# A change to a kernel

A Trainium2 kernel in Tile for eight cores. Each change is traced through the code before it is run; then its result is given, and at the end why.

## The inputs

From the reference program:

~~~python
D_MODEL = 1024
BATCH = 1
SEQ = 512
DEPTH = 2
N_MIXERS = 2
CHUNK = 128
GMLP_WIDTH = 2 * D_MODEL
GMLP_GROUPS = 8
GMLP_GROUP_DIM = GMLP_WIDTH // GMLP_GROUPS
FOX_HEAD_DIM = 64
FOX_HEADS = D_MODEL // FOX_HEAD_DIM
FOX_WIDTH = FOX_HEADS * FOX_HEAD_DIM
Q_BLOCK = 128
D_FF = 4 * D_MODEL
N_GMLP = (DEPTH + 1) // 2
N_FOX = DEPTH // 2
RMS_EPS = 1e-6
LN_EPS = 1e-5
kernel_name = "hybrid_gmlp_fox_sqrelu_trunk"
_drawn_inputs = setup_float32
def setup_float32(seed: int = 0) -> dict:
    key = jax.random.key(0)
    ks = jax.random.split(key, 20)
    f32 = jnp.float32
    D, E, G, W, H, Dh = D_MODEL, GMLP_WIDTH, GMLP_GROUPS, FOX_WIDTH, FOX_HEADS, FOX_HEAD_DIM
    nrm = lambda k, shape, s: jax.random.normal(k, shape, f32) * s
    x = nrm(ks[0], (BATCH, SEQ, D), 1.0)
    gmlp_w_in = nrm(ks[1], (N_GMLP, D, 2 * E), D ** -0.5)
    gmlp_ln_g = 1.0 + nrm(ks[2], (N_GMLP, E), 0.02)
    gmlp_ln_b = nrm(ks[3], (N_GMLP, E), 0.02)
    gmlp_w_s = nrm(ks[4], (N_GMLP, G, CHUNK, CHUNK), CHUNK ** -0.5)
    gmlp_b_s = 1.0 + nrm(ks[5], (N_GMLP, G, CHUNK), 0.1)
    gmlp_w_out = nrm(ks[6], (N_GMLP, E, D), E ** -0.5)
    fox_w_in = nrm(ks[7], (N_FOX, D, 4 * W + H), D ** -0.5)
    fox_b_f = jnp.linspace(0.0, 4.0, H, dtype=f32)[None, :] + nrm(ks[8], (N_FOX, H), 0.1)
    fox_q_g = 1.0 + nrm(ks[9], (N_FOX, Dh), 0.02)
    fox_k_g = 1.0 + nrm(ks[10], (N_FOX, Dh), 0.02)
    fox_w_out = nrm(ks[11], (N_FOX, W, D), W ** -0.5)
    mix_norm_g = 1.0 + nrm(ks[12], (DEPTH, D), 0.02)
    mlp_norm_g = 1.0 + nrm(ks[13], (DEPTH, D), 0.02)
    mlp_w1 = nrm(ks[14], (DEPTH, D, D_FF), D ** -0.5)
    mlp_w2 = nrm(ks[15], (DEPTH, D_FF, D), D_FF ** -0.5)
    return {"x": x, "gmlp_w_in": gmlp_w_in, "gmlp_ln_g": gmlp_ln_g, "gmlp_ln_b": gmlp_ln_b,
            "gmlp_w_s": gmlp_w_s, "gmlp_b_s": gmlp_b_s, "gmlp_w_out": gmlp_w_out,
            "fox_w_in": fox_w_in, "fox_b_f": fox_b_f, "fox_q_g": fox_q_g, "fox_k_g": fox_k_g,
            "fox_w_out": fox_w_out, "mix_norm_g": mix_norm_g, "mlp_norm_g": mlp_norm_g,
            "mlp_w1": mlp_w1, "mlp_w2": mlp_w2}
def setup_float32(seed=0):
    import zlib
    import numpy as np
    out = dict(_drawn_inputs(seed))
    spreads = {}
    factors = {'gmlp_ln_g': 6.803,
     'gmlp_ln_b': 7.147,
     'fox_q_g': 8.0,
     'fox_k_g': 8.0,
     'mix_norm_g': 3.215}
    for name, (base, spread) in spreads.items():
        noise = np.random.default_rng([zlib.crc32(name.encode()), seed]).standard_normal(out[name].shape)
        drawn = base * np.exp(spread * noise) if base else spread * noise
        out[name] = __import__('jax').numpy.asarray(drawn.astype(out[name].dtype))
    for name, factor in factors.items():
        out[name] = (out[name] * factor).astype(out[name].dtype)
    return out
def setup_inputs():
    return {k: jnp.asarray(v).astype(jnp.bfloat16) for k, v in setup_float32(0).items()}
~~~

## The kernel

This version passes the check below.

~~~python
from concourse import bass, mybir
BF = mybir.dt.bfloat16
F32 = mybir.dt.float32
ALU = mybir.AluOpType
ACTF = mybir.ActivationFunctionType
AX = mybir.AxisListType
GROUPS = [list(range(8))]
NCH = 4
I32 = mybir.dt.int32
ALL8 = ("core_a", "core_b", "hbm")
def input_shard_spec():
    return {
        "gmlp_ln_g": (None, ALL8),
        "gmlp_ln_b": (None, ALL8),
        "gmlp_w_s": (None, ALL8, None, None),
        "gmlp_b_s": (None, ALL8, None),
        "gmlp_w_out": (None, ALL8, None),
        "fox_b_f": (None, ALL8),
        "fox_w_out": (None, ALL8, None),
        "mlp_w1": (None, None, ALL8),
        "mlp_w2": (None, ALL8, None),
    }
ORDER = (
    "A.0.1 Aq.1.0 A.1.1 Aq.0.0 Ax.0.0 Ax.1.0 B.0.0 CSP.0.0 A.2.1 Aq.2.0 Lg.0.0 Aq.3.0 B.1.0 A.3.0 Ax.2.0 "
    "Ax.3.0 L1a.0.0 C1.0.0 B.2.0 C1b.0.0 L1b.0.0 CST.0.0 C1.1.0 C1b.1.0 B.3.0 KW.9.1 L2a.0.0 KW.5.1 "
    "TB.0.0 C2.0.0 L2b.0.0 C2.1.0 C3.0.0 C3.1.0 C1.2.0 C1b.2.0 C1.3.0 C4.0.2 C2.2.0 C1b.3.0 C4.1.2 C2.3.0 "
    "C3.2.0 C3.3.0 R0.0.0 C4.2.2 R0.1.1 C4.3.0 S0.0.1 R0.2.1 LFa.0.0 M1.0.0 M1.1.0 M2.0.2 S0.1.1 S0.2.1 "
    "LFb.0.0 R1.0.3 M1.2.0 FWa.0.1 M2.1.2 S1.0.2 LFo.0.0 R0.3.0 FWb.0.0 Fm.0.1 M2.2.2 R1.1.3 F1a.0.1 "
    "F1.0.0 F1b.0.1 Fb.0.0 Fv.0.1 S1.1.2 Fq.0.0 R1.2.3 Fm.1.1 M1.3.0 KW.0.0 F1.1.0 F1a.1.0 F1b.1.1 "
    "L3a.0.0 Fd.0.0 Fb.1.0 Fv.1.1 Fd.1.0 Fq.1.0 M2.3.2 S0.3.0 S1.2.1 KW.7.0 KW.3.0 F2.0.1 Fe.0.0 F2.1.1 "
    "Fe.1.0 L3b.0.0 F30.0.0 F31.0.0 F30.1.0 R1.3.1 Fm.2.1 F4.0.2 Fr0.0.0 Fr1.0.0 Fr0.1.0 F1a.2.0 Frr.0.0 "
    "F31.1.0 F5.0.0 S1.3.2 W3a.0.3 F1.2.0 KW.1.0 F1b.2.1 Fm.3.1 KW.2.0 L4a.0.0 Fb.2.0 Fq.2.0 F1.3.0 "
    "F1a.3.0 L4b.0.0 Fd.2.0 Fr1.1.0 F1b.3.1 Fv.2.1 Fv.3.1 F6.0.0 Fq.3.0 Fb.3.0 Fe.2.0 Frr.1.0 KW.6.0 "
    "F2.2.0 Fd.3.0 F7.0.2 F4.1.3 F2.3.1 F30.2.0 F31.2.0 Fr0.2.0 Fr1.2.0 Fe.3.0 Frr.2.0 F5.1.0 F30.3.0 "
    "F31.3.0 KW.4.0 F6.1.1 R2.0.0 Fr1.3.0 F4.2.3 F7.1.1 F5.2.0 Fr0.3.0 Frr.3.0 F4.3.3 F6.2.1 W3b.0.1 "
    "S2.0.0 F5.3.0 R2.1.2 F7.2.0 F6.3.1 Nq.0.1 N1.0.0 S2.1.2 R2.2.3 Nr.0.0 Nq.1.1 F7.3.2 KW.8.0 N1.1.0 "
    "N2.0.2 R2.3.3 S2.2.2 Nr.2.0 Nr.1.0 R3.0.2 Nq.2.1 N2.1.2 S2.3.2 N1.2.0 R3.1.2 N1.3.0 Nq.3.1 OUT.0.0 "
    "N2.2.1 N2a.3.1 OUT.1.0 Nr.3.0 N2b.3.1 R3.2.1 R3a.3.1 R3b.3.0 OUT.2.0 OUTa.3.0 OUTb.3.0 "
)
def kernel(tc, ins, outs):
    nc = tc.nc
    V, S, G, PE, SY = nc.vector, nc.scalar, nc.gpsimd, nc.tensor, nc.sync
    out = outs[0]
    with (
        tc.sbuf_pool(name="w", bufs=1) as wp,
        tc.sbuf_pool(name="rx", bufs=1) as rp,
        tc.sbuf_pool(name="act", bufs=2) as ap_,
        tc.psum_pool(name="pa", bufs=1) as pa,
        tc.psum_pool(name="pb", bufs=1) as pb,
        tc.manual_schedule(),
    ):
        uid = [0]
        ring = [0, 0]
        def one(shape, dt, name):
            return wp.tile(shape, dt, name=name)
        def psa(shape, dt=F32):
            uid[0] += 1
            ring[0] += 1
            return pa.tile(shape, dt, name=f"pa{uid[0]}", tag=f"a{ring[0] % 4}")
        def psb(shape, dt=F32):
            uid[0] += 1
            ring[1] += 1
            return pb.tile(shape, dt, name=f"pb{uid[0]}", tag=f"b{ring[1] % 4}")
        def tmp(shape, dt, tag, bufs=2):
            uid[0] += 1
            return ap_.tile(shape, dt, name=f"{tag}{uid[0]}", tag=tag, bufs=bufs)
        mm = PE.matmul
        SYNC = mybir.DependencyInfo(mybir.DependencyClass.Sync, mybir.DependencyReason.DATA)
        xt = [one([128, 1024], BF, f"xt{c}") for c in range(NCH)]
        rows = one([128, 128], BF, "rows")
        warm = one([128, 2], F32, "warm")
        onesm = one([128, 128], BF, "onesm")
        V.memset(warm[:], 0.0)
        V.memset(onesm[:], 1.0 / 1024)
        gin = one([128, 8, 512], BF, "gin")
        gin_src = ins["gmlp_w_in"][0].rearrange("(k p) f -> p k f", p=128)
        SY.dma_start(out=xt[0][:], in_=ins["x"][0, 0:128, :])
        SY.dma_start(out=rows[0:16, :], in_=ins["mix_norm_g"].rearrange("i (k p) -> (i k) p", p=128))
        S.activation(warm[:, 1:2], warm[:, 0:1], ACTF.Gelu_apprx_tanh)
        SY.dma_start(out=xt[1][:], in_=ins["x"][0, 128:256, :])
        sp_pid = SY.partition_id()
        ac_pid = S.partition_id()
        for k0, n, eng, pid in ((4, 4, S, ac_pid), (0, 4, SY, sp_pid)):
            ks = slice(k0, k0 + n)
            for j in range(2):
                eng.dma_start(out=gin[:, ks, 256 * j : 256 * j + 256], in_=gin_src[:, ks, bass.ds(pid * 256 + 2048 * j, 256)])
        SY.dma_start(out=xt[2][:], in_=ins["x"][0, 256:384, :])
        SY.dma_start(out=xt[3][:], in_=ins["x"][0, 384:512, :])
        ws_raw = one([128, 128], BF, "ws_raw")
        SY.dma_start(out=ws_raw[:], in_=ins["gmlp_w_s"][0, 0])
        lng = one([128, 256], BF, "lng")
        lnb = one([128, 256], BF, "lnb")
        SY.dma_start(out=lng[:], in_=ins["gmlp_ln_g"][0].partition_broadcast(128))
        SY.dma_start(out=lnb[:], in_=ins["gmlp_ln_b"][0].partition_broadcast(128))
        SY.dma_start(out=rows[34:35, :], in_=ins["gmlp_b_s"][0])
        SY.dma_start(out=rows[16:32, :], in_=ins["mlp_norm_g"].rearrange("i (k p) -> (i k) p", p=128))
        for r, g in ((32, "fox_q_g"), (33, "fox_k_g")):
            SY.dma_start(out=rows[r : r + 1, :].rearrange("o (h d) -> o h d", h=2), in_=ins[g][0:1, :].unsqueeze(1).to_broadcast([1, 2, 64]))
        gout = one([128, 2, 1024], BF, "gout")
        gout_src = ins["gmlp_w_out"][0].rearrange("(k p) f -> p k f", p=128)
        w1 = [one([128, 8, 512], BF, f"w1_{i}") for i in range(2)]
        w2 = [one([128, 4, 1024], BF, f"w2_{i}") for i in range(2)]
        fw = one([128, 8, 514], BF, "fw")
        fout = one([128, 1024], BF, "fout")
        bf_bc = one([128, 2], BF, "bf_bc")
        fsrc = ins["fox_w_in"][0].rearrange("(k p) f -> p k f", p=128)
        last = {}
        def act(*args, **kw):
            last["act"] = S.activation(*args, **kw)
            return last["act"]
        def ld(o, i):
            d = SY.dma_start(out=o, in_=i)
            if "act" in last:
                tc.add_manual_dep(d.ins, last["act"].ins.name, SYNC, reason="pace the weight loads")
        def load_gout(c):
            for q in range(2):
                ld(gout[:, q], gout_src[:, q])
        def load_w1(i, h):
            sa = ins["mlp_w1"][i].rearrange("(k p) f -> p k f", p=128)
            for q in (2 * h, 2 * h + 1):
                ld(w1[i][:, 2 * q : 2 * q + 2, :], sa[:, 2 * q : 2 * q + 2, :])
        def load_w2(i, h):
            sb = ins["mlp_w2"][i].rearrange("(k p) f -> p k f", p=128)
            for q in (2 * h, 2 * h + 1):
                ld(w2[i][:, q], sb[:, q])
        def load_fw(h):
            if h == 0:
                ld(fw[:, :, 256:258], fsrc[:, :, bass.ds(sp_pid * 2 + 4096, 2)])
            ks = slice(4 * h, 4 * h + 4)
            for j in range(4):
                ld(fw[:, ks, 128 * j + j // 2 * 2 : 128 * j + j // 2 * 2 + 128], fsrc[:, ks, bass.ds(sp_pid * 128 + 1024 * j, 128)])
        def load_fo(c):
            ld(bf_bc[:], ins["fox_b_f"][0].partition_broadcast(128))
            ld(fout[:], ins["fox_w_out"][0])
        loads = dict(
            Lg=load_gout,
            L1a=lambda c: load_w1(0, 0),
            L1b=lambda c: load_w1(0, 1),
            L2a=lambda c: load_w2(0, 0),
            L2b=lambda c: load_w2(0, 1),
            LFa=lambda c: load_fw(0),
            LFb=lambda c: load_fw(1),
            LFo=load_fo,
            L3a=lambda c: load_w1(1, 0),
            L3b=lambda c: load_w1(1, 1),
            L4a=lambda c: load_w2(1, 0),
            L4b=lambda c: load_w2(1, 1),
        )
        ident = one([128, 128], BF, "ident")
        identf = one([128, 128], F32, "identf")
        trif = one([128, 128], BF, "trif")
        cmask = one([128, 128], BF, "cmask")
        mhalf = one([128, 8], F32, "mhalf")
        wsm = one([128, 128], BF, "wsm")
        qT = [one([128, 128], BF, f"qT{c}") for c in range(NCH)]
        G.memset(ident[:], 0.0)
        G.affine_select(out=ident[:], in_=ident[:], pattern=[[-1, 128]], compare_op=ALU.not_equal, fill=1.0, base=0, channel_multiplier=1)
        V.memset(trif[:], -1.0)
        V.memset(cmask[:], 0.0)
        V.memset(mhalf[:], -0.5)
        eps = one([128, 1], F32, "eps")
        V.memset(eps[:], 1e-6)
        V.tensor_copy(identf[:], ident[:])
        G.affine_select(out=trif[:], in_=trif[:], pattern=[[1, 128]], compare_op=ALU.is_ge, fill=0.0, base=0, channel_multiplier=-1)
        G.affine_select(out=cmask[:], in_=cmask[:], pattern=[[-1, 128]], compare_op=ALU.is_ge, fill=-1e30, base=0, channel_multiplier=1)
        dv_pid = V.partition_id()
        def keep_warm(n):
            spin = psa([128, 128])
            for _ in range(n):
                PE.matmul(spin[:], onesm[:], onesm[:], start=True, stop=True)
        keep_warm(24)
        cols = one([128, 40], F32, "cols")
        gmix0 = cols[:, 0:8]
        gmix1 = cols[:, 8:16]
        gmlp0 = cols[:, 16:24]
        gmlp1 = cols[:, 24:32]
        qg, kg, bs = cols[:, 32:33], cols[:, 33:34], cols[:, 34:35]
        def bc(ap2, shape):
            return ap2.unsqueeze(2).to_broadcast(shape)
        def bcm(ap2, shape):
            return ap2.unsqueeze(1).to_broadcast(shape)
        rs = {}
        ag = {}
        for s in range(4):
            for c in range(NCH):
                if (s, c) != (3, NCH - 1):
                    rs[s, c] = rp.tile([128, 8, 128], BF, name=f"rs{s}_{c}")
                    ag[s, c] = rp.tile([128, 1024], BF, name=f"ag{s}_{c}")
        rsh = [rp.tile([128, 8, 64], BF, name=f"rsh{q}") for q in range(2)]
        agh = [rp.tile([128, 8, 64], BF, name=f"agh{q}") for q in range(2)]
        st = [rp.tile([128, 8, 6], F32, name=f"st{c}") for c in range(NCH)]
        mr = {(s, c): rp.tile([128, 128], F32, name=f"mr{s}_{c}") for s in (1, 2) for c in range(NCH)}
        souts = [t[:] for t in (*rs.values(), *ag.values(), *st, *mr.values(), *rsh, *agh)]
        nsem = 34 + 3 * NCH
        xo = [one([128, 8, 16], F32, f"xo{c}") for c in range(NCH)]
        z = [one([128, 512], BF, f"z{c}") for c in range(NCH)]
        vt = [one([128, 128], BF, f"vt{c}") for c in range(NCH)]
        kT = one([128, 512], BF, "kT")
        cbn = one([128, 2, 512], F32, "cbn")
        wsT = one([128, 128], BF, "wsT")
        with tc.collective(replica_groups=GROUPS, shared_outs=souts, sems=nsem) as cc:
            sems = iter(cc.sems)
            def bcast(dst, src, pat, kind):
                sem = next(sems)
                inc = cc.remote_dma_broadcast_einops(dst, src, remote_sem=sem, **{kind: pat})
                cc.wait_inc(sem, inc, acquire=[dst])
            live = {}
            def cp(eng, o, i, scale=None):
                if eng == "a":
                    act(o, i, ACTF.Copy, **({} if scale is None else {"scale": scale}))
                elif scale is None:
                    V.tensor_copy(o, i)
                else:
                    V.tensor_scalar(o, i, scale, None, ALU.mult)
            PAIR = ("av", "va", "aa", "vv")
            def A(c, v):
                if c == 0:
                    ct = psa([128, 16], BF)
                    PE.transpose(ct[:], rows[0:16, :], ident[0:16, 0:16])
                    V.tensor_copy(cols[:, 0:16], ct[:])
                xps = psa([128, 4, 128], BF), psb([128, 4, 128], BF)
                for k in range(8):
                    PE.transpose(xps[k // 4][:, k % 4, :], xt[c][:, 128 * k : 128 * k + 128], ident[:])
                hT = tmp([128, 8, 128], BF, "hT", 3)
                V.tensor_tensor(hT[:, 0:4], xps[0][:], bc(gmix0[:, 0:4], [128, 4, 128]), ALU.mult)
                if v:
                    V.tensor_tensor(hT[:, 4:8], xps[1][:], bc(gmix0[:, 4:8], [128, 4, 128]), ALU.mult)
                else:
                    for k in range(4):
                        act(hT[:, 4 + k], xps[1][:, k], ACTF.Copy, scale=gmix0[:, 4 + k : 5 + k])
                live["hT", c] = hT, xps
                if c == 0:
                    keep_warm(12)
            def Aq(c, v):
                sq = tmp([128, 8, 128], BF, "snd2", 2)
                rstd = tmp([128, 1], F32, "rstdx", 4)
                act(sq[:].rearrange("p a b -> p (a b)"), xt[c][:], ACTF.Square, scale=1.0 / 32, accum_out=rstd[:])
                V.tensor_scalar(rstd[:], rstd[:], 1e-6, None, ALU.add)
                G.tensor_tensor(rstd[:], rstd[:], mhalf[:, 0:1], ALU.pow)
                live["rstd", c] = rstd
            def Ax(c, v):
                for q in range(2):
                    V.tensor_copy(xo[c][:, 4 * q : 4 * q + 4], live["hT", c][1][q][:, :, bass.ds(dv_pid * 16, 16)])
            def B(c, v):
                hT, rstd = live["hT", c][0], live["rstd", c]
                uv = psa([128, 512])
                for k in (4, 5, 6, 7, 0, 1, 2, 3):
                    mm(uv[:], hT[:, k, :], gin[:, k, :], start=(k == 4), stop=(k == 3))
                act(z[c][:], uv[:], ACTF.Gelu_apprx_tanh, scale=rstd[:])
                bst = tmp([128, 6], F32, "bst", 4)
                V.bn_stats(bst[:], z[c][:, 256:512])
                bcast(st[c][:], bst[:], "R p f -> S p R f", "repeat")
            def CSP(c, v):
                G.affine_select(out=wsm[:], in_=ws_raw[:], pattern=[[-1, 128]], compare_op=ALU.is_ge, fill=0.0, base=0, channel_multiplier=1)
            def CST(c, v):
                ct3 = psa([128, 36], BF)
                PE.transpose(ct3[:, 0:35], rows[0:35, :], ident[0:35, 0:35])
                V.tensor_copy(cols[:, 16:35], ct3[:, 16:35])
                V.tensor_scalar(qg, qg, 0.125, None, ALU.mult)
                wps = psa([128, 128], BF)
                PE.transpose(wps[:], wsm[:], ident[:])
                V.tensor_copy(wsT[:], wps[:])
            def evac_a2a(s, c, pA, pB, v):
                snd = tmp([128, 8, 8, 16], BF, "snd", 3)
                sv = snd[:].rearrange("p s d t -> p d s t")
                cp(PAIR[v][0], sv[:, 0:4], pA[:].rearrange("p d (s t) -> p d s t", s=8))
                cp(PAIR[v][1], sv[:, 4:8], pB[:].rearrange("p d (s t) -> p d s t", s=8))
                bcast(rs[s, c][:], snd[:].rearrange("p s d t -> p s (d t)"), "R p S f -> S p R f", "rearrange")
            def tree(s, c):
                t1 = tmp([128, 4, 128], BF, "t1", 1)
                V.tensor_tensor(t1[:], rs[s, c][:, 0:4], rs[s, c][:, 4:8], ALU.add)
                t2 = tmp([128, 2, 128], BF, "t2", 1)
                V.tensor_tensor(t2[:], t1[:, 0:2], t1[:, 2:4], ALU.add)
                y = tmp([128, 128], F32, "yv")
                V.tensor_tensor(y[:], t2[:, 0], t2[:, 1], ALU.add)
                return y[:]
            def reduce_rs(s, c, v):
                if v:
                    return tree(s, c).rearrange("p (d t) -> p d t", d=8)
                yp = psa([128, 128])
                for r in range(8):
                    mm(yp[:], ident[:], rs[s, c][:, r, :], start=(r == 0), stop=(r == 7))
                return yp[:].rearrange("p (d t) -> p d t", d=8)
            def send_x(s, c, a, b, op=ALU.add):
                h = tmp([128, 16, 8], BF, "h", 4)
                V.tensor_tensor(h[:].rearrange("p t d -> p d t"), a, b, op)
                bcast(ag[s, c][:].rearrange("p (r f) -> p r f", r=8), h[:].rearrange("p t d -> p (t d)"), "R p f -> S p R f", "repeat")
                return h
            def send_ms(s, c, h, v):
                m = tmp([128, 16], F32, "msend", 4)
                if v == 2:
                    ss = psa([128, 16, 8])
                    mm(ss[:], onesm[:], h[:], start=True, stop=True)
                    V.tensor_reduce(m[:], ss[:], AX.X, ALU.add)
                else:
                    ss = psa([128, 16])
                    for k in range(8):
                        mm(ss[:], onesm[:], h[:, :, k], start=(k == 0), stop=(k == 7))
                    cp("av"[v], m[:], ss[:])
                bcast(mr[s, c][:].rearrange("p (r t) -> p r t", r=8), m[:], "R p f -> S p R f", "repeat")
            def mean_sq(s, c, v):
                if v:
                    dst = tmp([128, 1], F32, "mcv", 4)
                    diag = tmp([128, 128], BF, "diag", 1)
                    V.tensor_tensor_reduce(diag[:], mr[s, c][:], identf[:], 1.0, 0.0, ALU.mult, ALU.add, dst[:])
                else:
                    dst = psa([128, 1])
                    mm(dst[:], mr[s, c][0:1, :], identf[0:1, 0:1], start=True, stop=True)
                return dst
            def rhs(s, c, k):
                return ag[s, c][:].rearrange("p (n d) -> p d n", d=8)[:, k]
            def C1(c, v):
                mv = tmp([128, 2], F32, "mv", 4)
                V.bn_aggr(mv[:], st[c][:].rearrange("p r f -> p (r f)"))
                rv = tmp([128, 1], F32, "rv", 4)
                V.tensor_scalar(rv[:], mv[:, 1:2], 1e-5, None, ALU.add)
                G.tensor_tensor(rv[:], rv[:], mhalf[:, 0:1], ALU.pow)
                live["mv", c] = mv, rv
            def C1b(c, v):
                v1 = tmp([128, 256], F32, "v1", 3)
                V.scalar_tensor_tensor(v1[:], z[c][:, 256:512], live["mv", c][0][:, 0:1], lng[:], ALU.subtract, ALU.mult)
                live["v1", c] = v1
            def C2(c, v):
                v1, rv = live["v1", c], live["mv", c][1]
                vn = tmp([128, 256], BF, "vn", 3)
                V.scalar_tensor_tensor(vn[:], v1[:], rv[:], lnb[:], ALU.mult, ALU.add)
                sp = psa([128, 256])
                mm(sp[:], wsT[:], vn[:], start=True, stop=True)
                live["sp", c] = sp
            def C3(c, v):
                o = tmp([128, 256], BF, "o")
                V.scalar_tensor_tensor(o[:], live["sp", c][:], bs, z[c][:, 0:256], ALU.add, ALU.mult)
                ops = psa([128, 2, 128], BF)
                for j in range(2):
                    PE.transpose(ops[:, j, :], o[:, 128 * j : 128 * j + 128], ident[:])
                oT = tmp([128, 2, 128], BF, "oT", 3)
                cp("av"[v], oT[:], ops[:])
                live["oT", c] = oT
            def C4(c, v):
                oT = live["oT", c]
                pp = [psb([128, 4, 128]) for _ in range(2)]
                for d in range(8):
                    for k in range(2):
                        mm(pp[d // 4][:, d % 4, :], gout[:, k, 128 * d : 128 * d + 128], oT[:, k, :], start=(k == 0), stop=(k == 1))
                evac_a2a(0, c, *pp, v)
            def R0(c, v):
                y = reduce_rs(0, c, v)
                V.tensor_tensor(xo[c][:], xo[c][:], y, ALU.add)
                send_x(0, c, xo[c][:], bc(gmlp0, [128, 8, 16]), ALU.mult)
                sq = tmp([128, 8, 16], BF, "sqo", 4)
                act(sq[:], xo[c][:], ACTF.Square)
                live["sq", c] = sq
            def S0(c, v):
                r2 = tmp([128, 16], F32, "r2", 4)
                if v:
                    ss = psa([128, 8, 16])
                    mm(ss[:], onesm[:], live["sq", c][:], start=True, stop=True)
                    V.tensor_reduce(r2[:], ss[:].rearrange("p d t -> p t d"), AX.X, ALU.add)
                    V.tensor_scalar(r2[:], r2[:], 1e-6, None, ALU.add)
                else:
                    ss = psa([128, 16])
                    for k in range(8):
                        mm(ss[:], onesm[:], live["sq", c][:, k, :], start=(k == 0), stop=(k == 7))
                    V.tensor_scalar(r2[:], ss[:], 1e-6, None, ALU.add)
                V.reciprocal(r2[:], r2[:])
                live["r2", c] = r2
            def fold(w, g, q, v):
                for j, eng in enumerate(("vvva", "vvaa", "aaaa", "vvvv")[v]):
                    k = 4 * q + j
                    cp(eng, w[:, k], w[:, k], g[:, k : k + 1])
            def FWb(c, v):
                fold(fw, gmix1, 1, v)
            def m1(s, i, c):
                hp = psa([128, 4, 128])
                for f in range(4):
                    for k in range(8):
                        mm(hp[:, f, :], w1[i][:, k, 128 * f : 128 * f + 128], rhs(s, c, k), start=(k == 0), stop=(k == 7))
                r = tmp([128, 8, 64], BF, "relu", 2)
                act(r[:].rearrange("p a b -> p (a b)"), hp[:].rearrange("p a b -> p (a b)"), ACTF.Relu)
                a = tmp([128, 4, 128], BF, "sqr", 3)
                rv = r[:].rearrange("p a b -> p (a b)")
                V.tensor_tensor(a[:].rearrange("p a b -> p (a b)"), rv, rv, ALU.mult)
                live["a", s, c] = a
            def M1(c, v):
                m1(0, 0, c)
            def N1(c, v):
                m1(2, 1, c)
            def M2(c, v):
                a = live["a", 0, c]
                pp = [psb([128, 4, 128]) for _ in range(2)]
                for d in range(8):
                    for k in range(4):
                        mm(pp[d // 4][:, d % 4, :], w2[0][:, k, 128 * d : 128 * d + 128], a[:, k, :], start=(k == 0), stop=(k == 3))
                evac_a2a(1, c, *pp, v)
            def R1(c, v):
                y = reduce_rs(1, c, v // 2)
                y2 = tmp([128, 8, 16], F32, "y2", 3)
                V.tensor_tensor(y2[:], y, bcm(live["r2", c][:], [128, 8, 16]), ALU.mult)
                h = send_x(1, c, y2[:], xo[c][:])
                square(c, h, v % 2)
                V.tensor_tensor(xo[c][:], xo[c][:], y2[:], ALU.add)
            def square(c, h, v):
                sq = tmp([128, 16, 8], BF, "sqh", 4)
                if v:
                    V.tensor_tensor(sq[:], h[:], h[:], ALU.mult)
                else:
                    act(sq[:], h[:], ACTF.Square)
                live["sqh", c] = sq
            def S1(c, v):
                send_ms(1, c, live["sqh", c], v)
            def S2(c, v):
                send_ms(2, c, live["sqh", c], v)
            def F1(c, v):
                pq = psa([128, 258])
                for k in range(8):
                    mm(pq[:], rhs(1, c, k), fw[:, k, 0:258], start=(k == 0), stop=(k == 7))
                pv = psa([128, 256])
                for k in range(8):
                    mm(pv[:], rhs(1, c, k), fw[:, k, 258:514], start=(k == 0), stop=(k == 7))
                live["pj", c] = pq, pv
            def Fm(c, v):
                live["mc", c] = mean_sq(1, c, v)
            def F1a(c, v):
                mc = live["mc", c]
                rh = tmp([128, 1], F32, "rh", 4)
                eq = tmp([128, 1], F32, "eq", 4)
                if v != 1:
                    V.tensor_scalar(eq[:], mc[:], 1e-6, 1e-12, ALU.mult, ALU.add)
                if v:
                    act(rh[:], mc[:], ACTF.Ln, bias=eps[:])
                    act(rh[:], rh[:], ACTF.Exp, scale=-0.5)
                if v == 1:
                    V.tensor_scalar(eq[:], mc[:], 1e-6, 1e-12, ALU.mult, ALU.add)
                if not v:
                    V.tensor_scalar(rh[:], mc[:], 1e-6, None, ALU.add)
                    G.tensor_tensor(rh[:], rh[:], mhalf[:, 0:1], ALU.pow)
                live["rh", c] = rh, eq
            def F1b(c, v):
                pq = live["pj", c][0]
                rq = tmp([128, 4], F32, "rq", 4)
                for j in range(4):
                    sq = tmp([128, 64], F32, "sqq", 2)
                    act(sq[:], pq[:, 64 * j : 64 * j + 64], ACTF.Square, scale=0.125, accum_out=rq[:, j : j + 1])
                eq = live["rh", c][1]
                if v:
                    act(rq[:], rq[:], ACTF.Ln, bias=eq[:])
                    act(rq[:], rq[:], ACTF.Exp, scale=-0.5)
                else:
                    V.tensor_scalar(rq[:], rq[:], eq[:], None, ALU.add)
                    G.tensor_tensor(rq[:], rq[:], mhalf[:, 0:4], ALU.pow)
                live["rq", c] = rq
            def Fb(c, v):
                u = tmp([128, 2], F32, "u", 4)
                V.scalar_tensor_tensor(u[:], live["pj", c][0][:, 256:258], live["rh", c][0][:], bf_bc[:], ALU.mult, ALU.add)
                e = tmp([128, 2], F32, "e", 4)
                V.scalar_tensor_tensor(e[:], u[:], -1.0, u[:], ALU.mult, ALU.min)
                act(e[:], e[:], ACTF.Exp)
                sp = tmp([128, 2], F32, "sp", 4)
                act(sp[:], e[:], ACTF.Ln, bias=1.0)
                live["u", c] = u, sp
            def Fq(c, v):
                qn = tmp([128, 4, 64], F32, "qn", 2)
                V.tensor_tensor(qn[:], live["pj", c][0][:, 0:256].rearrange("p (j f) -> p j f", j=4), bc(live["rq", c][:], [128, 4, 64]), ALU.mult)
                live["qn", c] = qn
            def Fv(c, v):
                pv, rh = live["pj", c][1], live["rh", c][0][:]
                cp("av"[v], vt[c][:], pv[:, 0:128], rh)
                sg = tmp([128, 128], F32, "sg", 4)
                V.tensor_scalar(sg[:], pv[:, 128:256], rh, -34.0, ALU.mult, ALU.max)
                act(sg[:], sg[:], ACTF.Exp, scale=-1.0)
                live["sg", c] = sg
            def Fd(c, v):
                u, sp = live["u", c]
                hi = tmp([128, 2], BF, "lfhi", 4)
                V.scalar_tensor_tensor(hi[:], u[:], 0.0, sp[:], ALU.min, ALU.subtract)
                lf = tmp([128, 2], F32, "lf", 4)
                V.scalar_tensor_tensor(lf[:], u[:], 0.0, sp[:], ALU.min, ALU.subtract)
                lo = tmp([128, 2], BF, "lflo", 4)
                V.tensor_tensor(lo[:], lf[:], hi[:], ALU.subtract)
                live["lf", c] = hi, lo
            def F2(c, v):
                qn = live["qn", c]
                qkT = [psa([128, 128]) for _ in range(2)]
                for j in range(2):
                    PE.transpose(qkT[j][:], qn[:, 2 * j : 2 * j + 2, :].rearrange("p a b -> p (a b)"), identf[:])
                cp("va"[v], qT[c][:], qkT[0][:], qg)
                cp("av"[v], kT[:, 128 * c : 128 * c + 128], qkT[1][:], kg)
            def Fe(c, v):
                cb = psa([128, 2, 128])
                for h in range(2):
                    for j, lf in enumerate(live["lf", c]):
                        mm(cb[:, h, :], lf[:, h : h + 1].to_broadcast([128, 128]), trif[:], start=(j == 0), stop=(j == 1))
                dst = cbn[:, :, 128 * c : 128 * c + 128]
                if c == 0:
                    V.tensor_copy(dst, cb[:])
                else:
                    V.tensor_tensor(dst, cb[:], cbn[:, :, 128 * c - 1 : 128 * c].to_broadcast([128, 2, 128]), ALU.add)
            def F3(h, c):
                n = 128 * (c + 1)
                sc = psa([128, 512])
                hs = slice(64 * h, 64 * h + 64)
                mm(sc[:, 0:n], qT[c][hs, :], kT[hs, 0:n], start=True, stop=False)
                mm(sc[:, n - 128 : n], ident[:], cmask[:], start=False, stop=True)
                L = tmp([128, 512], F32, "L", 2)
                nm = tmp([128, 1], F32, "nm", 4)
                V.tensor_tensor_reduce(L[:, 0:n], sc[:, 0:n], cbn[:, h, 0:n], -1.0, 3e38, ALU.add, ALU.min, nm[:])
                P = tmp([128, 512], BF, "P", 4)
                rsum = tmp([128, 1], F32, "rsum", 8)
                act(P[:, 0:n], L[:, 0:n], ACTF.Exp, scale=-1.0, bias=nm[:], accum_out=rsum[:])
                live["P", h, c] = P, rsum
            def Fr(h, c, v):
                rsum = live["P", h, c][1]
                hs = slice(64 * h, 64 * h + 64)
                if ("sgr", c) not in live:
                    live["sgr", c] = tmp([128, 128], F32, "sgr", 4)
                act(live["sgr", c][:, hs], live["sg", c][:, hs], ACTF.Ln, scale=rsum[:], bias=rsum[:])
            def Frr(c, v):
                act(live["sgr", c][:], live["sgr", c][:], ACTF.Exp, scale=-1.0)
            def F4(c, v):
                pts = []
                for h in range(2):
                    pt = psa([128, 4, 128], BF)
                    P = live["P", h, c][0]
                    for j in range(c + 1):
                        PE.transpose(pt[:, j, :], P[:, 128 * j : 128 * j + 128], ident[:])
                    PT = tmp([128, 4, 128], BF, "PT", 4)
                    cp(PAIR[v][h], PT[:, 0 : c + 1, :], pt[:, 0 : c + 1, :])
                    pts.append(PT)
                live["PT", c] = pts
            def F5(c, v):
                ot = psa([128, 128])
                og = tmp([128, 128], BF, "og", 3)
                for h in range(2):
                    hs = slice(64 * h, 64 * h + 64)
                    for j in range(c + 1):
                        mm(ot[:, hs], live["PT", c][h][:, j, :], vt[j][:, hs], start=(j == 0), stop=(j == c))
                V.tensor_tensor(og[:], ot[:], live["sgr", c][:], ALU.mult)
                live["og", c] = og
            def F6(c, v):
                ogp = psa([128, 128], BF)
                PE.transpose(ogp[:], live["og", c][:], ident[:])
                ogT = tmp([128, 128], BF, "ogT", 3)
                cp("av"[v], ogT[:], ogp[:])
                live["ogT", c] = ogT
            def F7(c, v):
                pp = [psb([128, 4, 128]) for _ in range(2)]
                for d in range(8):
                    mm(pp[d // 4][:, d % 4, :], fout[:, 128 * d : 128 * d + 128], live["ogT", c][:], start=True, stop=True)
                evac_a2a(2, c, *pp, v)
            def R2(c, v):
                y = reduce_rs(2, c, v // 2)
                square(c, send_x(2, c, y, xo[c][:]), v % 2)
            def Nq(c, v):
                mc = mean_sq(2, c, v)
                r2 = tmp([128, 1], F32, "r2n", 4)
                V.tensor_scalar(r2[:], mc[:], 1e-6, None, ALU.add)
                V.reciprocal(r2[:], r2[:])
                live["r2n", c] = r2
            def Nr(c, v):
                src = ag[2, c][:].rearrange("p (n d) -> p d n", d=8)
                if c < NCH - 1:
                    res = tmp([128, 128], BF, "res", 3)
                    V.tensor_copy(res[:].unsqueeze(1), src[:, bass.ds(dv_pid, 1)])
                    live["res", c] = res
                else:
                    sel = tmp([128, 64], BF, "sel", 1)
                    V.tensor_copy(sel[:], ident[:, bass.ds((dv_pid % 2) * 64, 64)])
                    live["sel"] = sel
                    for q in range(2):
                        res = tmp([128, 128], BF, f"resh{q}", 1)
                        V.tensor_copy(res[:].unsqueeze(1), src[:, bass.ds(dv_pid // 2 + 4 * q, 1)])
                        live["resh", q] = res
            def N2(c, v):
                a, r2 = live["a", 2, c], live["r2n", c]
                snd = tmp([128, 8, 128], BF, "snd2", 2)
                pp = [psb([128, 4, 128]) for _ in range(2)]
                for q in range(2):
                    for k in range(4):
                        mm(pp[q][:], a[:, k, :], w2[1][:, k, 512 * q : 512 * q + 512], start=(k == 0), stop=(k == 3))
                for q in range(2):
                    cp(PAIR[v][q], snd[:, 4 * q : 4 * q + 4], pp[q][:], r2[:])
                bcast(rs[3, c][:], snd[:], "R p S f -> S p R f", "rearrange")
            def R3(c, v):
                yp = psa([128, 128])
                mm(yp[:], live["res", c][:], ident[:], start=True, stop=(v == 2))
                h = tmp([128, 128], BF, "hlast", 2)
                if v == 2:
                    V.tensor_tensor(h[:], tree(3, c), yp[:], ALU.add)
                else:
                    for r in range(8):
                        mm(yp[:], ident[:], rs[3, c][:, r, :], start=False, stop=(r == 7))
                    cp("av"[v], h[:], yp[:])
                bcast(ag[3, c][:].rearrange("p (r f) -> p r f", r=8), h[:], "R p f -> S p R f", "repeat")
            def N2h(q, c, v):
                a, r2 = live["a", 2, c], live["r2n", c]
                snd = tmp([128, 8, 64], BF, "relu", 2)
                pp = [psb([128, 4, 64]) for _ in range(2)]
                for b in range(2):
                    for k in range(4):
                        d0 = 512 * q + 256 * b
                        mm(pp[b][:], a[:, k, :], w2[1][:, k, d0 : d0 + 256], start=(k == 0), stop=(k == 3))
                for b in range(2):
                    cp(PAIR[v][b], snd[:, 4 * b : 4 * b + 4], pp[b][:], r2[:])
                bcast(rsh[q][:], snd[:], "R p S f -> S p R f", "rearrange")
            def R3h(q, c, v):
                yp = psa([128, 64])
                mm(yp[:], live["resh", q][:], live["sel"][:], start=True, stop=False)
                for r in range(8):
                    mm(yp[:], ident[:], rsh[q][:, r, :], start=False, stop=(r == 7))
                h = tmp([128, 64], BF, "hlasth", 2)
                cp("av"[v], h[:], yp[:])
                bcast(agh[q][:], h[:], "R p f -> S p R f", "repeat")
            def OUT(c, v):
                SY.dma_start(out=out[0, 128 * c : 128 * c + 128, :], in_=ag[3, c][:])
            def OUTh(q, c):
                SY.dma_start(out=out[0, 128 * c : 128 * c + 128, 512 * q : 512 * q + 512], in_=agh[q][:].rearrange("p r f -> p (r f)"))
            stages = dict(A=A, Aq=Aq, B=B, C1=C1, C2=C2, C3=C3, C4=C4, R0=R0, S0=S0, M1=M1, M2=M2, R1=R1)
            stages.update(F1=F1, F1a=F1a, F1b=F1b, S1=S1, S2=S2, Fb=Fb, Fq=Fq, Fv=Fv, Fd=Fd, Fm=Fm, Frr=Frr, CSP=CSP, Ax=Ax, C1b=C1b, Nr=Nr, CST=CST, F2=F2, Fe=Fe,  F4=F4, F5=F5, F6=F6, F7=F7)
            stages.update(R2=R2, Nq=Nq, N1=N1, N2=N2, R3=R3, OUT=OUT, FWb=FWb)
            stages["F30"] = lambda c, v: F3(0, c)
            stages["F31"] = lambda c, v: F3(1, c)
            stages["Fr0"] = lambda c, v: Fr(0, c, v)
            stages["Fr1"] = lambda c, v: Fr(1, c, v)
            stages["N2a"] = lambda c, v: N2h(0, c, v)
            stages["N2b"] = lambda c, v: N2h(1, c, v)
            stages["R3a"] = lambda c, v: R3h(0, c, v)
            stages["R3b"] = lambda c, v: R3h(1, c, v)
            stages["OUTa"] = lambda c, v: OUTh(0, c)
            stages["OUTb"] = lambda c, v: OUTh(1, c)
            stages["FWa"] = lambda c, v: fold(fw, gmix1, 0, v)
            stages["W3a"] = lambda c, v: fold(w1[1], gmlp1, 0, v)
            stages["W3b"] = lambda c, v: fold(w1[1], gmlp1, 1, v)
            stages["TB"] = lambda c, v: S.preload_act_table_set("natural_log_exp_and_others")
            stages.update({k: (lambda f: lambda c, v: f(c))(f) for k, f in loads.items()})
            stages["KW"] = lambda c, v: keep_warm((0, 8, 4)[v]) if v else None
            for item in ORDER.split():
                name, c, v = item.split(".")
                stages[name](int(c), int(v))
~~~

## The check

Each version is built for the chip and then run in the instruction-level simulator with its race detector on. The run must end, and the outputs must be finite and agree with the reference within bounds. A version can fail by a data race, a semaphore race, a deadlock, NaN or inf, wrong values, a read of memory that it has not written, or a refusal by the build. The simulator fills memory that was never written with NaN and refuses most reads of bytes that still belong to an earlier tile. Tile gives a tile its slot at its first write; tiles of one tag take their slots in the order in which the code first writes them, while other ready work may be reordered; a deadlock over slots is found when the kernel is built. The race detector takes semaphore waits and drains, with what follows from them, as order. Queue order serves between TensorE's matmuls and transposes, except in the row-tile case below; on another engine it does not order a compute instruction's write after an earlier compute instruction's read, whatever the distance. It also counts as data races, when nothing orders them, two engines on one PSUM bank and 32-partition quadrant, reads included; two matmuls from different row tiles of one tiling mode into one bank and quadrant; and two Pool instructions in which different Q7 cores both read or both write the same 16 partitions, the cores being counted from each operand's start partition. A wait on an engine's compute instruction covers its earlier compute instructions. Most reads of SBUF or PSUM bytes last written under another tensor's name are refused, padding included.

## Change 1, to the kernel above

~~~diff
--- before.py
+++ after.py
@@ -21,21 +21,21 @@
         "mlp_w2": (None, ALL8, None),
     }
 ORDER = (
-    "A.0.1 Aq.1.0 A.1.1 Aq.0.0 Ax.0.0 Ax.1.0 B.0.0 CSP.0.0 A.2.1 Aq.2.0 Lg.0.0 Aq.3.0 B.1.0 A.3.0 Ax.2.0 "
-    "Ax.3.0 L1a.0.0 C1.0.0 B.2.0 C1b.0.0 L1b.0.0 CST.0.0 C1.1.0 C1b.1.0 B.3.0 KW.9.1 L2a.0.0 KW.5.1 "
-    "TB.0.0 C2.0.0 L2b.0.0 C2.1.0 C3.0.0 C3.1.0 C1.2.0 C1b.2.0 C1.3.0 C4.0.2 C2.2.0 C1b.3.0 C4.1.2 C2.3.0 "
-    "C3.2.0 C3.3.0 R0.0.0 C4.2.2 R0.1.1 C4.3.0 S0.0.1 R0.2.1 LFa.0.0 M1.0.0 M1.1.0 M2.0.2 S0.1.1 S0.2.1 "
-    "LFb.0.0 R1.0.3 M1.2.0 FWa.0.1 M2.1.2 S1.0.2 LFo.0.0 R0.3.0 FWb.0.0 Fm.0.1 M2.2.2 R1.1.3 F1a.0.1 "
-    "F1.0.0 F1b.0.1 Fb.0.0 Fv.0.1 S1.1.2 Fq.0.0 R1.2.3 Fm.1.1 M1.3.0 KW.0.0 F1.1.0 F1a.1.0 F1b.1.1 "
-    "L3a.0.0 Fd.0.0 Fb.1.0 Fv.1.1 Fd.1.0 Fq.1.0 M2.3.2 S0.3.0 S1.2.1 KW.7.0 KW.3.0 F2.0.1 Fe.0.0 F2.1.1 "
-    "Fe.1.0 L3b.0.0 F30.0.0 F31.0.0 F30.1.0 R1.3.1 Fm.2.1 F4.0.2 Fr0.0.0 Fr1.0.0 Fr0.1.0 F1a.2.0 Frr.0.0 "
-    "F31.1.0 F5.0.0 S1.3.2 W3a.0.3 F1.2.0 KW.1.0 F1b.2.1 Fm.3.1 KW.2.0 L4a.0.0 Fb.2.0 Fq.2.0 F1.3.0 "
-    "F1a.3.0 L4b.0.0 Fd.2.0 Fr1.1.0 F1b.3.1 Fv.2.1 Fv.3.1 F6.0.0 Fq.3.0 Fb.3.0 Fe.2.0 Frr.1.0 KW.6.0 "
-    "F2.2.0 Fd.3.0 F7.0.2 F4.1.3 F2.3.1 F30.2.0 F31.2.0 Fr0.2.0 Fr1.2.0 Fe.3.0 Frr.2.0 F5.1.0 F30.3.0 "
-    "F31.3.0 KW.4.0 F6.1.1 R2.0.0 Fr1.3.0 F4.2.3 F7.1.1 F5.2.0 Fr0.3.0 Frr.3.0 F4.3.3 F6.2.1 W3b.0.1 "
-    "S2.0.0 F5.3.0 R2.1.2 F7.2.0 F6.3.1 Nq.0.1 N1.0.0 S2.1.2 R2.2.3 Nr.0.0 Nq.1.1 F7.3.2 KW.8.0 N1.1.0 "
-    "N2.0.2 R2.3.3 S2.2.2 Nr.2.0 Nr.1.0 R3.0.2 Nq.2.1 N2.1.2 S2.3.2 N1.2.0 R3.1.2 N1.3.0 Nq.3.1 OUT.0.0 "
-    "N2.2.1 N2a.3.1 OUT.1.0 Nr.3.0 N2b.3.1 R3.2.1 R3a.3.1 R3b.3.0 OUT.2.0 OUTa.3.0 OUTb.3.0 "
+    "A.0.1 Aq.0.0 A.1.0 Ax.0.0 Aq.1.0 B.0.0 Ax.1.0 A.2.1 Aq.2.0 B.1.0 KW.6.0 Lg.0.0 A.3.0 Ax.2.0 Aq.3.0 "
+    "C1.1.0 L1a.0.0 C1.0.0 B.2.0 Ax.3.0 C1b.0.0 CSP.0.0 L1b.0.0 C1b.1.0 B.3.0 CST.0.0 L2a.0.0 KW.0.1 "
+    "TB.0.0 KW.2.1 L2b.0.0 C2.0.0 C2.1.0 C3.0.0 KW.8.0 KW.5.1 C3.1.0 C1.2.0 C1b.2.0 C1.3.0 C4.0.2 C2.2.0 "
+    "C1b.3.0 C4.1.2 C2.3.0 C3.2.0 C3.3.1 R0.0.0 C4.2.2 R0.1.1 C4.3.1 S0.0.0 LFa.0.0 KW.1.0 R0.2.1 M1.0.0 "
+    "LFb.0.0 R0.3.1 S0.1.1 M1.1.0 FWa.0.1 M2.0.1 S0.3.1 S0.2.0 LFo.0.0 M1.2.0 M2.1.2 FWb.0.3 R1.0.3 "
+    "M2.2.2 S1.0.0 L3a.0.0 R1.1.2 Fm.0.1 R1.2.3 F1a.0.2 M1.3.0 S1.1.0 F1.0.0 F1b.0.1 S1.2.0 Fb.0.0 Fq.0.0 "
+    "Fv.0.1 Fm.1.1 Fm.2.1 L3b.0.0 F1a.1.0 W3a.0.3 L4a.0.0 F1.1.0 F1b.1.1 Fb.1.0 Fv.1.1 F1a.2.0 Fq.1.0 "
+    "F1.2.0 F1b.2.1 Fd.0.0 Fv.2.1 Fb.2.0 Fd.1.0 M2.3.2 Fq.2.0 Fd.2.0 Fe.0.0 F2.0.1 Fe.1.0 KW.3.0 L4b.0.0 "
+    "F2.1.1 Fe.2.0 F31.0.0 F30.0.0 F30.1.0 F2.2.0 KW.4.0 F31.1.0 R1.3.1 F4.0.2 Fr1.0.0 Fr0.0.0 F4.1.0 "
+    "Frr.0.0 Fr0.1.0 Fr1.1.0 F30.2.0 S1.3.1 F5.0.0 Frr.1.0 Fr0.2.0 F31.2.0 F5.1.0 F6.0.0 Fm.3.1 F1a.3.0 "
+    "W3b.0.3 F1.3.0 F1b.3.1 F6.1.0 Fb.3.0 F7.0.2 Fq.3.0 Fv.3.1 Fd.3.0 F2.3.0 Fr1.2.0 F7.1.0 Fe.3.0 KW.9.0 "
+    "F4.2.2 Frr.2.0 F30.3.0 F31.3.0 F5.2.0 Fr1.3.0 R2.0.1 F6.2.1 F4.3.1 R2.1.2 KW.7.0 Fr0.3.0 Frr.3.0 "
+    "F7.2.3 S2.0.0 F5.3.0 Nr.1.0 N1.0.0 Nr.0.0 F6.3.0 R2.2.2 S2.1.2 N1.1.0 Nq.0.1 Nq.1.1 F7.3.2 N2.0.1 "
+    "R2.3.3 N2.1.2 R3.0.2 Nr.2.0 S2.2.2 N1.2.0 Nq.2.1 S2.3.2 R3.1.2 OUT.0.0 N1.3.0 Nr.3.0 N2.2.2 Nq.3.1 "
+    "OUT.1.0 N2a.3.1 N2b.3.1 R3.2.1 R3a.3.1 R3b.3.0 OUT.2.0 OUTa.3.0 OUTb.3.0 "
 )
 def kernel(tc, ins, outs):
     nc = tc.nc
@@ -256,10 +256,10 @@
                 ct3 = psa([128, 36], BF)
                 PE.transpose(ct3[:, 0:35], rows[0:35, :], ident[0:35, 0:35])
                 V.tensor_copy(cols[:, 16:35], ct3[:, 16:35])
-                V.tensor_scalar(qg, qg, 0.125, None, ALU.mult)
                 wps = psa([128, 128], BF)
                 PE.transpose(wps[:], wsm[:], ident[:])
                 V.tensor_copy(wsT[:], wps[:])
+                V.tensor_scalar(qg, qg, 0.125, None, ALU.mult)
             def evac_a2a(s, c, pA, pB, v):
                 snd = tmp([128, 8, 8, 16], BF, "snd", 3)
                 sv = snd[:].rearrange("p s d t -> p d s t")
~~~

### Trace

1. Diff, hunk by hunk.
- `ORDER` is rewritten. Every stage keeps its body; sequence and some `v` flags change. Touched by order: the PSUM rings `a0..a3` and `b0..b3`, all `tmp` tags, the order in which `next(sems)` hands out semaphores, and the fold and load positions.
- `CST`: `V.tensor_scalar(qg, qg, 0.125, ...)` moves after the `wsT` copy. It touches `cols[:, 32:33]`.
- No `bufs`, shape or ring size changes.

2. The `CST` hunk. Who reads `qg`? Only `F2`, by `cp("va"[v], qT[c][:], qkT[0][:], qg)`. The writer before it is `V.tensor_copy(cols[:, 16:35], ...)`, still earlier in the same stage, and `CST.0.0` stands far before `F2.0.1`. Tile tracks the write-after-write and the later read. The value is the same, so this hunk is closed.

3. Does any stage use a `live` entry before it is made? `C1.1.0` follows `B.1.0`. `C1b.0.0` follows `C1.0.0`. `CSP.0.0` precedes `CST.0.0`. `S0.3.1` follows `R0.3.1`. `R1.0.3`, `R1.1.2` and `R1.2.3` follow `S0.0`, `S0.1` and `S0.2`. `Fm.0..2` follow `S1.0..2`. `F1.0.0` follows `FWa.0.1` and `FWb.0.3`. `F30.2.0` follows `F2.2.0` and `Fe.2.0`. `N1.0.0` follows `W3a`, `W3b` and both `L3` loads. `R3.0.2` follows `Nr.0.0`. No name is missing, and the build meets no KeyError.

4. The early `a` ring, one tile per tag. `keep_warm(24)` is #1. `A.0` takes #2, #3 and #4; `A.1` #5; `B.0` #6; `A.2` #7. #7 reuses #3, whose last reader is `Ax.0.0`, before it. `B.1` takes #8; `A.3` takes #9 on #5's tag, after `Ax.1.0`. `B.2` #10; `B.3` #11 on #7's tag, after `Ax.2.0`. `CST` takes #12 and #13; #13 reuses #9, after `Ax.3.0`. The two active KW entries next take #14 and #15, `C2.0` #16, `C2.1` #17, `C3.0` #18, `KW.5.1` #19, `C3.1` #20 (on #16's tag, read by `C3.0`). `C2.2` takes #21 on #17's tag, read in `C3.1`. This part of the ring turns freely.

5. The `tmp` tags of the front part.
- `hT`, 3 slots: `A.3` reuses `A.0`'s, read by `B.0.0` before it.
- `v1`, 3: `C1b.3` reuses `C1b.0`'s, read by `C2.0.0` before it.
- `oT`, 3: `C3.3.1` reuses `C3.0`'s, read by `C4.0.2` before it.
- `sqr`, 3: `M1.3.0` reuses `M1.0`'s, read by `M2.0.1` before it.
- `sqh`, 4: `R2.0.1` reuses `R1.0`'s, read by `S1.0.0` before it.

All five have their readers in front of the reuse.

6. The tags of the fox part. `P`, 4: the fifth tile is `F30.2.0`, and the tile of `F31.0.0` is read by `F4.0.2` earlier. `PT`, 4: `F4.2.2` reuses `F4.0`'s pair, read by `F5.0.0` earlier. `og`, 3: `F5.3` reuses `F5.0`'s, read by `F6.0.0`. These hold.

7. Now `qn`: `qn = tmp([128, 4, 64], F32, "qn", 2)`, two slots. The only reader is `F2`: `PE.transpose(qkT[j][:], qn[:, 2 * j : 2 * j + 2, :]...)`. The old list has `Fq.0.0`, `Fq.1.0`, `F2.0.1`, `F2.1.1`, and only then `Fq.2.0`. The new list has `Fq.0.0`, `Fq.1.0`, `Fq.2.0`, `Fd.2.0`, `Fe.0.0`, `F2.0.1`. So the third `qn` tile is first written while the slots hold tiles 0 and 1, neither yet read by any printed earlier stage. Is that only a stall, which PE could clear by running `F2.0` ahead of the blocked VectorE instruction?

8. Wait of `Fq.2`: its `V.tensor_tensor(qn[:], live["pj", 2][0]...)` needs tile 0's slot, hence both transposes of `F2.0` finished. What do those transposes wait for? The data are ready: `Fq.0` wrote tile 0 and `identf` is old. Their outputs are `psa` tiles. Counting from `F1.2.0`:
- `pq` of `F1.2` is n.
- `pv` of `F1.2` is n+1.
- `M2.3.2` takes only `psb` tiles, and `Fv.2`, `Fb.2`, `Fd.*` take none.
- `Fe.0.0` takes `cb` as n+2.
- `F2.0.1` takes `qkT[0]` as n+3 and `qkT[1]` as n+4.

With four tags, n+4 shares its tag with n. Absolute numbers agree: `F1.0` has #36 and #37, `S1.2` #38, `F1.1` #39 and #40, `F1.2` #41 and #42, `Fe.0` #43, `F2.0` #44 and #45. Both #41 and #45 are on `a1`.

9. Who must release #41? Its readers are `F1b.2.1`, `Fb.2.0` and `Fq.2.0`, the last through `live["pj", c][0][:, 0:256]`. So the second transpose of `F2.0` waits for `Fq.2`, and `Fq.2` waits for the second transpose of `F2.0` to read tile 0 of `qn`. Through tile 0's slot the cycle has two members. No reordering breaks it here: tiles of one tag are first written in code order, so #45 cannot precede the release of #41, and `tc.manual_schedule()` keeps each engine's instructions in the written order. Could the third `qn` take the other slot? That holds tile 1, whose reader `F2.1.1` is later still and, in the TensorE order that `tc.manual_schedule()` fixes, stands behind the transpose into #45. The blockage stands.

10. The remaining places, briefly. `F2.1` and later reuse tags whose readers stand before: `Fe.1` #46 after `Fv.2` (#42), `R1.3.1` #56 after `F30.1` (#52), `F1.3` #67 and #68 after `F5.0` and `F31.2`, `Fe.3` #72 after `Fv.3` (#68), `F4.3` #81 after `F5.2` (#77). `sqr` for `N1.3.0` reuses `N1.0`'s, read by `N2.0.1` before it. The `b` ring is always written and evacuated within one stage, apart from the `A`/`Ax` pairs already ordered. `next(sems)` is still consumed in one program order by all cores. Nothing else appears.

11. Weighing. The changed lines otherwise keep producers before consumers. The two-slot `qn` tag is asked for a third tile before `F2.0.1`, and the PSUM tag of `F2.0`'s second output is held by the very `pq` that `Fq.2.0` must still read. That is certain on every schedule and is a slot cycle, which the build should find before anything is simulated. The forecast is a deadlock.

Verdict before the run: it deadlocks (chance of passing: 3 in 100).

### Result

The version deadlocked.

~~~text
concourse.bass_interp.DeadlockException: Deadlock detected!
Tile pa214_1320 (needed by I-1322, InstMatmult from kernel.py::485) is waiting for a slot of tag 'a1' of pool 'pa' (bufs=1); all of that tag's slots are held by pa188_1214.
Tile qn208_1305 (needed by I-1306, InstTensorTensor from kernel.py::463) is waiting for a slot of tag 'qn' of pool 'act' (bufs=2); all of that tag's slots are held by qn166_1142, qn187_1212.
If the tiles on a line above must be live at the same time, raise bufs= for their tag or give some of them another tag.
Core 0, ins I-1308, InstTensorScalarPtr from kernel.py::475 deadlocked waiting for instruction I-1306, InstTensorTensor from kernel.py::463 to start in instruction I-1308
Core 0, ins I-1310, InstTensorScalarPtr from kernel.py::477 deadlocked waiting for instruction I-1308, InstTensorScalarPtr from kernel.py::475 to start in instruction I-1310
Core 0, ins I-1312, InstTensorTensor from kernel.py::479 deadlocked waiting for instruction I-1310, InstTensorScalarPtr from kernel.py::477 to complete in instruction I-1312
Core 0, ins I-1312, InstTensorTensor from kernel.py::479 deadlocked waiting for instruction I-1308, InstTensorScalarPtr from kernel.py::475 to complete in instruction I-1312
Core 0, ins I-1318, InstTensorCopy from kernel.py::495 deadlocked waiting for instruction I-1312, InstTensorTensor from kernel.py::479 to start in instruction I-1318
Core 0, ins I-1324, InstTensorScalarPtr from kernel.py::214 deadlocked waiting for instruction I-1322, InstMatmult from kernel.py::485 to complete in instruction I-1324
Core 0, ins I-1324, InstTensorScalarPtr from kernel.py::214 deadlocked waiting for instruction I-1318, InstTensorCopy from kernel.py::495 to start in instruction I-1324
Core 0, ins I-1326, InstMatmult from kernel.py::492 deadlocked waiting for instruction I-1322, InstMatmult from kernel.py::485 to start in instruction I-1326
[cut]
~~~

## Trying a fix

Steps 7 to 9 found this fault: `qn208_1305` is the third `qn` tile, held off by `qn166_1142` and `qn187_1212`. `pa214_1320` is #45, the second transpose output of `F2.0`, and `pa188_1214` is #41, the `pq` of `F1.2`. `F2.0.1` must precede `Fq.2.0` and `Fe.0.0`.

~~~diff
--- before.py
+++ after.py
@@ -29,5 +29,5 @@
     "M2.2.2 S1.0.0 L3a.0.0 R1.1.2 Fm.0.1 R1.2.3 F1a.0.2 M1.3.0 S1.1.0 F1.0.0 F1b.0.1 S1.2.0 Fb.0.0 Fq.0.0 "
     "Fv.0.1 Fm.1.1 Fm.2.1 L3b.0.0 F1a.1.0 W3a.0.3 L4a.0.0 F1.1.0 F1b.1.1 Fb.1.0 Fv.1.1 F1a.2.0 Fq.1.0 "
-    "F1.2.0 F1b.2.1 Fd.0.0 Fv.2.1 Fb.2.0 Fd.1.0 M2.3.2 Fq.2.0 Fd.2.0 Fe.0.0 F2.0.1 Fe.1.0 KW.3.0 L4b.0.0 "
+    "F1.2.0 F1b.2.1 Fd.0.0 Fv.2.1 Fb.2.0 Fd.1.0 M2.3.2 F2.0.1 Fq.2.0 Fd.2.0 Fe.0.0 Fe.1.0 KW.3.0 L4b.0.0 "
     "F2.1.1 Fe.2.0 F31.0.0 F30.0.0 F30.1.0 F2.2.0 KW.4.0 F31.1.0 R1.3.1 F4.0.2 Fr1.0.0 Fr0.0.0 F4.1.0 "
     "Frr.0.0 Fr0.1.0 Fr1.1.0 F30.2.0 S1.3.1 F5.0.0 Frr.1.0 Fr0.2.0 F31.2.0 F5.1.0 F6.0.0 Fm.3.1 F1a.3.0 "
~~~

`F2.0` now takes #43 and #44, whose tags were last held by #39 and #40 of `F1.1`; `Fq.1.0` and `Fv.1.1` read these earlier. Its transposes then free the first `qn` slot for `Fq.2`. `Fe.0` takes #45 after `Fq.2` has read #41. Numbers from #46 on stay, and `Fq.3` follows `F2.1`. No space is added. The remaining risk is a second fault hidden behind the deadlock; recounting both rings and the tags shows none. Chance of passing: 92 in 100.

The patched version passed the check.

The pass confirms that placing `F2.0.1` ahead of `Fq.2.0` and `Fe.0.0` cures the deadlock; no second fault showed, and the patched version was not run on a chip. It gives up only the changed place of `F2.0`. "`F2.0.1` must precede `Fq.2.0` and `Fe.0.0`" is too strong: a third `qn` slot would also part the cycle, room permitting, and so would `Fd.0.0 Fe.0.0 F2.0.1` placed together before `F1.2.0`; `Fd.0.0` must come along, because `Fe.0.0` reads the `live["lf", 0]` that it makes.

## Why change 1 failed

The rule, from the message and the stated slot rule, is that a new tile waits until its slot's holder has been read, and tiles of one tag are first written in code order. A reader whose own output waits for the blocked write therefore cannot free the slot. In the passing kernel `F2.0.1` and `F2.1.1` stand before `Fq.2.0`, so two `qn` slots were enough.

On a chip. The build stops while the instructions are being ordered, so no program exists and nothing reaches a chip.

The trace in hindsight. The forecast was right, by the real cause. Steps 7 to 9 decided it, and the result settles the question in step 7, whether the wait was only a stall: it was not. A recount of the ring gives the trace's numbers, including 56, 67, 68, 72 and 81 in step 10. The trace named no second fault, and the patched version, which moves one stage and passes, shows none.

To carry over. When a stage order is rewritten, count for each small tag how many tiles are first written before the oldest one's reader, and then check whether that reader, or anything it waits for, stands behind the blocked write in an engine order that `tc.manual_schedule()` fixes, or needs a slot of any pool that is freed only by the blocked write or by something behind it. Here that slot was the PSUM tag held by an input of the blocked write.
